# A change to a kernel

A Trainium2 kernel in Tile for eight cores. Each change is traced through the code before it is run; then its result is given, and at the end why.

## The inputs

From the reference program:

~~~python
D_MODEL = 1024
BATCH = 1
SEQ = 512
DEPTH = 2
GRID_W = 64
N_MEM = 256
HEAD_DIM = 64
NA_HEADS = 6
NA_KH = 8
NA_KW = 16
DIL_PAIRS = ((128, 1), (512, 4), (2048, 16))
DIL_HEADS_PER_GROUP = 2
DIL_HEADS = 6
MEM_HEADS = 4
D_A = 384
D_B = 384
D_B_OUT = 128
D_M = 256
N_BRANCH = 3
D_IN = 3 * D_A + 3 * D_B + D_M + N_BRANCH * D_MODEL
D_FF = 2816
CONV_W = 3
Q_BLOCK = 128
RMS_EPS = 1e-6
NEG_INF = -1e30
kernel_name = 'hybrid_na_dilated_mem_encoder'
_drawn_inputs = setup_float32
def setup_float32(seed: int = 0) -> dict:
    key = jax.random.key(0)
    ks = jax.random.split(key, 20)
    f32 = jnp.float32
    def nrm(k, shape, scale):
        return jax.random.normal(k, shape, f32) * scale
    def gain(k, shape):
        return 1.0 + 0.05 * jax.random.normal(k, shape, f32)
    return {
        'x': nrm(ks[0], (BATCH, SEQ, D_MODEL), 1.0),
        'mem': nrm(ks[1], (BATCH, N_MEM, D_MODEL), 1.0),
        'mem_norm_g': gain(ks[2], (D_MODEL,)),
        'g_pre_mix': gain(ks[3], (DEPTH, D_MODEL)),
        'w_in': nrm(ks[4], (DEPTH, D_MODEL, D_IN), D_MODEL ** -0.5),
        'rpb_na': nrm(ks[5], (DEPTH, NA_HEADS, 2 * NA_KH - 1, 2 * NA_KW - 1), 0.5),
        'w_mem_kv': nrm(ks[6], (DEPTH, D_MODEL, 2 * D_M), D_MODEL ** -0.5),
        'b_gate': nrm(ks[7], (DEPTH, N_BRANCH, D_MODEL), 0.1),
        'w_br_a': nrm(ks[8], (DEPTH, D_A, D_MODEL), D_A ** -0.5),
        'w_br_b': nrm(ks[9], (DEPTH, D_B_OUT, D_MODEL), D_B_OUT ** -0.5),
        'w_br_m': nrm(ks[10], (DEPTH, D_M, D_MODEL), D_M ** -0.5),
        'w_out': nrm(ks[11], (DEPTH, D_MODEL, D_MODEL), D_MODEL ** -0.5),
        'g_post_mix': gain(ks[12], (DEPTH, D_MODEL)),
        'g_pre_ffn': gain(ks[13], (DEPTH, D_MODEL)),
        'w_up': nrm(ks[14], (DEPTH, D_MODEL, 2 * D_FF), D_MODEL ** -0.5),
        'conv_w': nrm(ks[15], (DEPTH, CONV_W, 2 * D_FF), CONV_W ** -0.5),
        'conv_b': nrm(ks[16], (DEPTH, 2 * D_FF), 0.02),
        'w_down': nrm(ks[17], (DEPTH, D_FF, D_MODEL), D_FF ** -0.5),
        'g_post_ffn': gain(ks[18], (DEPTH, D_MODEL)),
    }
def setup_float32(seed=0):
    import zlib
    import numpy as np
    out = dict(_drawn_inputs(seed))
    spreads = {}
    factors = {}
    for name, (base, spread) in spreads.items():
        noise = np.random.default_rng([zlib.crc32(name.encode()), seed]).standard_normal(out[name].shape)
        drawn = base * np.exp(spread * noise) if base else spread * noise
        out[name] = __import__('jax').numpy.asarray(drawn.astype(out[name].dtype))
    for name, factor in factors.items():
        out[name] = (out[name] * factor).astype(out[name].dtype)
    return out
def setup_inputs():
    return {k: jnp.asarray(v).astype(jnp.bfloat16) for k, v in setup_float32(0).items()}
~~~

## The kernel

This version passes the check below.

~~~python
import ml_dtypes
import numpy as np
import concourse.bass as bass
from concourse import mybir
BF = mybir.dt.bfloat16
F32 = mybir.dt.float32
ACTF = mybir.ActivationFunctionType
ALU = mybir.AluOpType
D = 1024
S = 512
EPS = 1e-6
NEG = -1e30
FF = 2816
FC = 352
GROUPS = [list(range(8))]
LNEXP = "natural_log_exp_and_others"
EXPTANH = "exp_and_others"
GELU = "gelu_apprx_tanh_and_others"
def input_shard_spec():
    return {"x": (None, ("core_a", "core_b", "hbm"), None)}
def _tables():
    p = np.arange(128)
    a = (p // 64)[:, None, None]
    cq = (p % 64)[:, None, None]
    dr = np.arange(15)[None, :, None]
    ck = np.arange(64)[None, None, :]
    v = (64 * (dr - 7 - a) + ck - cq).astype(np.float32)
    dist = np.abs(v)
    mask = np.zeros((8, 128, 15, 64), np.float32)
    cs = np.clip(cq - 8, 0, 48)
    na = np.where((ck >= cs) & (ck < cs + 16), 0.0, NEG) + np.zeros_like(v)
    mask[0:3] = na
    for g, dil in enumerate((1, 4, 16)):
        ok = (dist <= 64 * dil) & (np.mod(dist, dil) == 0)
        mask[3 + g] = np.where(ok, 0.0, NEG)
    pc = np.zeros((8, 128, 8), np.float32)
    pc[0:6, :, 0] = 1.0
    pc[6:8, :, 1] = 1.0
    for g in range(3):
        for h in range(2):
            pc[3 + g, :, 2 + h] = -(2.0 ** (-8.0 * (2 * g + h + 1) / 6.0))
    pc[0:3, :, 4] = 1.0
    em = np.zeros((8, 2, 128), np.float32)
    for r in range(8):
        em[r, r // 4, (r % 2) * 64:(r % 2) * 64 + 64] = 1.0
    bf = ml_dtypes.bfloat16
    return mask.reshape(8 * 128, 960).astype(bf), pc.reshape(8 * 128, 8), em.reshape(8, 256).astype(bf)
def kernel(tc, ins, outs):
    nc = tc.nc
    mask_np, pc_np, em_np = _tables()
    mask_d = nc.inline_tensor(mask_np, name="masktab")
    pc_d = nc.inline_tensor(pc_np, name="pctab")
    em_d = nc.inline_tensor(em_np, name="emtab")
    id_d = nc.inline_tensor(np.eye(128).astype(ml_dtypes.bfloat16), name="idtab")
    from contextlib import ExitStack
    with ExitStack() as es:
        wp = es.enter_context(tc.sbuf_pool(name="wp", bufs=1))
        cp = es.enter_context(tc.sbuf_pool(name="cp", bufs=1))
        ap = es.enter_context(tc.sbuf_pool(name="ap", bufs=1))
        a2 = es.enter_context(tc.sbuf_pool(name="a2", bufs=2))
        a4 = es.enter_context(tc.sbuf_pool(name="a4", bufs=4))
        a3 = es.enter_context(tc.sbuf_pool(name="a3", bufs=3))
        dp = es.enter_context(tc.tile_pool(name="dp", bufs=1, space=bass.MemoryType.DRAM))
        pm = es.enter_context(tc.psum_pool(name="pm", bufs=4))
        pt = es.enter_context(tc.psum_pool(name="pt", bufs=2))
        pv = es.enter_context(tc.psum_pool(name="pv", bufs=1))
        pg = es.enter_context(tc.psum_pool(name="pg", bufs=1))
        def ptile(pool):
            return pool.tile([128, 512], F32, name={id(pm): "pmt", id(pt): "ptp", id(pv): "pvt", id(pg): "pgt"}[id(pool)])
        def ttile():
            return ptile(pt)[:].bitcast(BF)
        acts, tables = [], []
        def behind(ins, before, why):
            tc.add_manual_dep(ins.ins, before.ins.name, mybir.DependencyInfo(mybir.DependencyClass.NoSync, mybir.DependencyReason.DATA), reason=why)
        loads = []
        def ld(out, in_):
            d = nc.sync.dma_start(out=out, in_=in_)
            if loads:
                behind(d, loads[-1], "load order")
            loads.append(d)
            return d
        def act(*args, **kw):
            a = nc.scalar.activation(*args, **kw)
            if tables:
                behind(a, tables[-1], "table")
            acts.append(a)
            return a
        def table(name):
            t = nc.scalar.preload_act_table_set(name)
            for a in acts:
                behind(t, a, "table")
            if tables and not acts:
                behind(t, tables[-1], "table")
            acts.clear()
            tables.append(t)
        v3 = lambda t: t.rearrange("p (k t) -> p k t", t=64)
        table(LNEXP)
        x_sb = cp.tile([64, D], BF, name="x_sb")
        ld(x_sb[:], ins["x"][0, :, :])
        idb = cp.tile([128, 128], BF, name="idb")
        nc.scalar.dma_start(out=idb[:], in_=id_d[:, :])
        mem_sb = cp.tile([128, 2, D], BF, name="mem_sb")
        ld(mem_sb[:], ins["mem"][0, :, :].rearrange("(a p) d -> p a d", p=128))
        vec0 = cp.tile([24, 128], BF, name="vec0")
        nc.scalar.dma_start(out=vec0[0:16, :], in_=ins["g_pre_mix"][:, :].rearrange("l (k c) -> (l k) c", c=128))
        nc.scalar.dma_start(out=vec0[16:24, :], in_=ins["mem_norm_g"][:].rearrange("(k c) -> k c", c=128))
        vec1 = cp.tile([128, 128], BF, name="vec1")
        nc.gpsimd.memset(vec1[:], 0.0)
        vrows = {"g_post_mix": 0, "g_pre_ffn": 16, "g_post_ffn": 32}
        pid = nc.sync.partition_id()
        third = (pid * 11) // 32
        qcol = pid * 128 + third * 768
        last = (pid + 1) // 8
        L = 64 + 930 * 2 + 64
        zb = cp.tile([64, 64], BF, name="zb")
        nc.gpsimd.memset(zb[:], 0.0)
        scr = dp.tile([64, L], BF, name="scr")
        h0 = (pid % 3) * 2
        def load_rpb(l):
            src = ins["rpb_na"][l, bass.ds(h0, 2), :, :].rearrange("h a b -> (h a b)").unsqueeze(0).to_broadcast([64, 930])
            ld(scr[:, 64 + 930 * l:64 + 930 * (l + 1)], src)
            if l == 1:
                ld(scr[:, L - 64:L], zb[:])
            else:
                ld(scr[:, 0:64], zb[:])
                ld(scr[:, 994:1058], zb[:])
        wqkv, wg, wup, wbr, wout, wmkv, wdn = {}, {}, {}, {}, {}, {}, {}
        def load_qkv(l, after=None):
            t = wp.tile([128, 3, 8, 128], BF, name="wqkv")
            if after is not None:
                after(t[0:1, 0, 0, 0:1])
            for i in range(3):
                if l == 0 and i == 2:
                    break
                ld(t[:, i, :, :], ins["w_in"][l, :, bass.ds(qcol + i * 384, 128)].rearrange("(k p) c -> p k c", p=128))
            wqkv[l] = t
        def load_gates(l):
            t = wp.tile([128, 8, 384], BF, name="wg")
            for j, b in enumerate((0, 2, 1)):
                ld(t[:, :, j * 128:(j + 1) * 128], ins["w_in"][l, :, bass.ds(pid * 128 + 2560 + 1024 * b, 128)].rearrange("(k p) c -> p k c", p=128))
            wg[l] = t
        def load_mid(l, after):
            t = wp.tile([128, 6, D], BF, name="wbr")
            after(t[0:1, 0, 0:1])
            ld(t[:, 0:3, :], ins["w_br_a"][l, :, :].rearrange("(k p) c -> p k c", p=128))
            ld(t[:, 3, :], ins["w_br_b"][l, :, :])
            ld(t[:, 4:6, :], ins["w_br_m"][l, :, :].rearrange("(k p) c -> p k c", p=128))
            wbr[l] = t
            t = wp.tile([128, 8, D], BF, name="wout")
            for j in range(4):
                ld(t[:, 2 * j:2 * j + 2, :], ins["w_out"][l, 256 * j:256 * j + 256, :].rearrange("(k p) c -> p k c", p=128))
            wout[l] = t
        def load_ffn(l, after):
            t = wp.tile([128, 2, 8, FC], BF, name="wup")
            after(t[0:1, 0, 0, 0:1])
            for half in range(2):
                ld(t[:, half, :, :], ins["w_up"][l, :, bass.ds(pid * FC + half * FF, FC)].rearrange("(k p) c -> p k c", p=128))
            wup[l] = t
            t = wp.tile([128, 3, D], BF, name="wdn")
            for j in range(3):
                n = 128 if j < 2 else 96
                ld(t[0:n, j, :], ins["w_down"][l, bass.ds(pid * FC + 128 * j, n), :])
            wdn[l] = t
        def load_mkv(l, halves=(0, 1), after=None):
            if l not in wmkv:
                wmkv[l] = wp.tile([128, 2, 8, 128], BF, name="wmkv")
            t = wmkv[l]
            if after is not None:
                after(t[0:1, 0, 0, 0:1])
            for i in halves:
                ld(t[:, i, :, :], ins["w_mem_kv"][l, :, bass.ds(last * 128 + i * 256, 128)].rearrange("(k p) c -> p k c", p=128))
        load_qkv(0)
        load_rpb(0)
        pc = cp.tile([128, 8], F32, name="pc")
        ld(pc[:], pc_d[bass.ds(pid * 128, 128), :])
        emb = cp.tile([8, 256], BF, name="emb")
        ld(emb[:], em_d[:, :])
        base = scr[:, :]
        rp = cp.tile([128, 2, 15, 64], BF, name="rp")
        nc.gpsimd.memset(rp[:], 0.0)
        def load_rp(l):
            for h in range(2):
                off = 64 + 930 * l + 465 * h + 15
                for a in range(2):
                    skew = bass.AP(tensor=base.tensor, offset=base.offset + off, ap=[[L - 1, 64], [31, 15 - a], [1, 64]])
                    ld(rp[64 * a:64 * a + 64, h, a:15, :], skew)
        eps = cp.tile([128, 1], F32, name="eps")
        nc.vector.memset(eps[:], EPS)
        ones = cp.tile([128, 128], BF, name="ones")
        nc.vector.memset(ones[:], 1.0)
        vi = wp.tile([128, 960], mybir.dt.int32, name="wup")
        nc.gpsimd.iota(vi[:], [[1, 960]], base=-448, channel_multiplier=-1)
        def gexpand(ncols, rows, name, src):
            t = cp.tile([128, ncols, 64], BF, name=name)
            nc.vector.tensor_copy(t[:], src[:, rows:rows + ncols].unsqueeze(2).to_broadcast([128, ncols, 64]))
            return t
        gps = ttile()
        nc.tensor.transpose(gps[:, 0:24], vec0[:], idb[0:24, 0:24])
        mgv = cp.tile([128, 8], F32, name="mgv")
        nc.vector.tensor_copy(mgv[:], gps[:, 16:24])
        gx = {}
        gx["g_pre_mix", 0] = gexpand(8, 0, "gpm0", gps)
        g1 = cp.tile([128, 8], F32, name="g1")
        nc.vector.tensor_copy(g1[:], gps[:, 8:16])
        gx["g_pre_mix", 1] = cp.tile([128, 8, 64], BF, name="gpm1")
        nc.gpsimd.tensor_copy(gx["g_pre_mix", 1][:], g1[:].unsqueeze(2).to_broadcast([128, 8, 64]))
        CH = ((0, 2), (2, 5), (5, 8))
        def warm(n, rhs, late=None):
            ps = ptile(pt)
            for _ in range(n):
                m = nc.tensor.matmul(ps[:, 0:rhs.shape[1]], lhsT=idb[:], rhs=rhs, start=True, stop=True, skip_group_check=True)
                if late is not None:
                    behind(m, late, "idle work")
        def gather(make_h, nwarm=18):
            ev, hs = [], []
            for c, (a, b) in enumerate(CH):
                h = a2.tile([128, (b - a) * 64], BF, name=f"h{c}")
                make_h(a, b, h)
                hs.append(h)
                ev.append(ap.tile([128, b - a, 512], BF, name=f"ev{c}"))
            with tc.collective(replica_groups=GROUPS, shared_outs=[e[:] for e in ev], sems=3) as cc:
                incs = [cc.remote_dma_broadcast_einops(e[:], v3(h[:]), remote_sem=sem, repeat="R p k t -> S p k (R t)") for e, h, sem in zip(ev, hs, cc.sems)]
                for e, inc, sem in zip(ev, incs, cc.sems):
                    cc.wait_inc(sem, inc, acquire=[e[:]])
            def after(region):
                behind(nc.gpsimd.tensor_copy(region, hs[2][0:1, 0:1]), cc.triggers[-1], "load window")
            trig.append(cc.triggers[-1])
            warm(nwarm, hs[0][:, 0:128])
            first_h.append(hs[0])
            def block(k):
                c = next(c for c, (a, b) in enumerate(CH) if a <= k < b)
                return ev[c][:, k - CH[c][0], :]
            return block, after
        sx = cp.tile([64, 1], F32, name="sx")
        junk = cp.tile([64, D], BF, name="junk")
        act(junk[:], x_sb[:], ACTF.Square, accum_out=sx[:])
        act(sx[:], sx[:], ACTF.Ln, bias=eps[0:64, :], scale=1.0 / D)
        xexp = act(sx[:], sx[:], ACTF.Exp, scale=-0.5)
        xs = cp.tile([64, D], BF, name="xs")
        nc.vector.tensor_scalar(xs[:], x_sb[:], sx[:], None, op0=ALU.mult)
        xps = ttile()
        for k in range(8):
            nc.tensor.transpose(xps[:, k * 64:(k + 1) * 64], xs[:, k * 128:(k + 1) * 128], idb[0:64, 0:64])
        def h_first(a, b, h):
            nc.vector.tensor_tensor(v3(h[:]), v3(xps[:, a * 64:b * 64]), gx["g_pre_mix", 0][:, a:b, :], op=ALU.mult)
        first_h, trig = [], []
        hx, after = gather(h_first, 22)
        hs0 = first_h[0]
        mask = cp.tile([128, 960], BF, name="mask")
        load_mkv(0, (0,), after)
        ld(mask[:], mask_d[bass.ds(pid * 128, 128), :])
        load_rp(0)
        load_mkv(0, (1,))
        ld(wqkv[0][:, 2, :, :], ins["w_in"][0, :, bass.ds(qcol + 768, 128)].rearrange("(k p) c -> p k c", p=128))
        load_gates(0)
        memT = cp.tile([128, 8, 256], BF, name="memT")
        mn = wp.tile([128, 2, D], BF, name="wout")
        ms = cp.tile([128, 2], F32, name="ms")
        for a in range(2):
            mj = wp.tile([128, D], BF, name="wbr")
            behind(act(mj[:], mem_sb[:, a, :], ACTF.Square, accum_out=ms[:, a:a + 1]), xexp, "x first")
        act(ms[:], ms[:], ACTF.Ln, bias=eps[:], scale=1.0 / D)
        mexp = act(ms[:], ms[:], ACTF.Exp, scale=-0.5)
        issued = [trig[0]]
        def lda(out, in_):
            d = nc.gpsimd.dma_start(out=out, in_=in_)
            behind(d, issued[-1], "after the exchange")
            issued.append(d)
        pida = nc.gpsimd.partition_id()
        for nm in ("g_post_mix", "g_pre_ffn", "g_post_ffn"):
            lda(out=vec1[vrows[nm]:vrows[nm] + 16, :], in_=ins[nm][:, :].rearrange("l (k c) -> (l k) c", c=128))
        lda(out=vec1[72:78, :], in_=ins["b_gate"][:, :, :].rearrange("l j c -> (l j) c")[:, bass.ds(pida * 128, 128)])
        cw = ins["conv_w"][:, :, :].rearrange("l t (h c) -> (l t h) c", h=2)
        cb = ins["conv_b"][:, :].rearrange("l (h c) -> (l h) c", h=2)
        for k in range(3):
            n = 128 if k < 2 else 96
            lda(out=vec1[78 + 12 * k:90 + 12 * k, 0:n], in_=cw[:, bass.ds(pida * FC + 128 * k, n)])
            lda(out=vec1[114 + 4 * k:118 + 4 * k, 0:n], in_=cb[:, bass.ds(pida * FC + 128 * k, n)])
        first = [None]
        def chain(ins_):
            if first[0] is not None:
                behind(ins_, first[0], "first products")
            first[0] = ins_
            return ins_
        top = [None]
        def topped(ins_):
            if top[0] is not None:
                behind(ins_, top[0], "first products")
            top[0] = ins_
            return ins_
        def project(l, qk, part, wrap):
            for i in range(2):
                for k in range(*part):
                    wrap(nc.tensor.matmul(qk[i][:], lhsT=wqkv[l][:, i, k, :], rhs=hx(k), start=(k == 0), stop=(k == 7)))
        qk0 = [ptile(pm), ptile(pm)]
        for a in range(2):
            nc.vector.tensor_scalar(mn[:, a, :], mem_sb[:, a, :], ms[:, a:a + 1], None, op0=ALU.mult)
        project(0, qk0, CH[0], chain)
        for a in range(2):
            mp = ttile()
            for k in range(8):
                chain(nc.tensor.transpose(mp[:, k * 128:(k + 1) * 128], mn[:, a, k * 128:(k + 1) * 128], idb[:]))
            topped(nc.vector.tensor_tensor(memT[:, :, a * 128:(a + 1) * 128], mp[:].rearrange("p (k t) -> p k t", t=128),
                                           mgv[:].unsqueeze(2).to_broadcast([128, 8, 128]), op=ALU.mult))
        project(0, qk0, CH[1], chain)
        xT = cp.tile([128, 512], F32, name="xT")
        xps2 = ttile()
        for k in range(8):
            chain(nc.tensor.transpose(xps2[:, k * 64:(k + 1) * 64], x_sb[:, k * 128:(k + 1) * 128], idb[0:64, 0:64]))
        act(xT[:], xps2[:, 0:512], ACTF.Copy)
        project(0, qk0, CH[2], chain)
        xg = ap.tile([128, 512], BF, name="xg")
        twos = cp.tile([128, 128], BF, name="twos")
        nc.vector.memset(twos[:], 2.0)
        kTm, vm = {}, {}
        def mem_kv(l, late):
            kTm[l] = cp.tile([128, 2, 256], BF, name="kTm")
            ps = ptile(pt)
            for k in range(8):
                m = nc.tensor.matmul(ps[:, 0:256], lhsT=wmkv[l][:, 0, k, :], rhs=memT[:, k, :], start=(k == 0), stop=(k == 7))
                behind(m, late, "memory after the projections")
            act(kTm[l][:], ps[:, 0:256].unsqueeze(1).to_broadcast([128, 2, 256]), ACTF.Copy, scale=pc[:, 1:2])
            vm[l] = cp.tile([128, 2, 256], BF, name="vm")
            ps = ptile(pt)
            for a in range(2):
                for k in range(8):
                    m = nc.tensor.matmul(ps[:, a * 128:(a + 1) * 128], lhsT=memT[:, k, a * 128:(a + 1) * 128], rhs=wmkv[l][:, 1, k, :], start=(k == 0), stop=(k == 7))
                    behind(m, late, "memory after the projections")
            act(vm[l][:], ps[:, 0:256].unsqueeze(1).to_broadcast([128, 2, 256]), ACTF.Copy, scale=pc[:, 1:2])
        bias = cp.tile([128, 2, 960], F32, name="bias")
        alb = cp.tile([128, 2, 960], F32, name="alb")
        dist = wp.tile([128, 960], F32, name="wdn")
        topped(nc.vector.scalar_tensor_tensor(dist[:], vi[:], -1.0, vi[:], op0=ALU.mult, op1=ALU.max))
        def make_bias(l, h, wrap):
            if l == 0:
                wrap(nc.vector.scalar_tensor_tensor(alb[:, h, :], dist[:], pc[:, 2 + h:3 + h], mask[:], op0=ALU.mult, op1=ALU.add))
            wrap(nc.vector.scalar_tensor_tensor(bias[:, h, :], rp[:, h, :, :].rearrange("p a b -> p (a b)"), pc[:, 4:5], alb[:, h, :], op0=ALU.mult, op1=ALU.add))
        def bc(t, n):
            return t[:].unsqueeze(1).to_broadcast([128, n, 64])
        slast = [None]
        def col_sum(pool, lhsT, blocks):
            ss = ptile(pool)
            parts = [(q, i) for q in blocks for i in range(q.shape[1] // 64)]
            for n, (q, i) in enumerate(parts):
                slast[0] = nc.tensor.matmul(ss[:, 0:64], lhsT=lhsT[:], rhs=q[:, i * 64:(i + 1) * 64], start=(n == 0), stop=(n == len(parts) - 1))
            return ss[:, 0:64]
        def rstd(ss):
            ln = a2.tile([128, 64], F32, name="ln")
            act(ln[:], ss, ACTF.Ln, bias=eps[:], scale=1.0 / D)
            rs = a2.tile([128, 64], F32, name="rs")
            act(rs[:], ln[:], ACTF.Exp, scale=-0.5)
            return rs
        flat = lambda t: t[:].rearrange("p k t -> p (k t)")
        def norms(ys, post, pre, cpool):
            w = 512 // len(ys)
            yg = ap.tile([128, 512], BF, name="yg")
            u = ap.tile([128, 512], BF, name="u")
            sq1, sq2, xy = [], [], []
            for c, y in enumerate(ys):
                s = slice(c * w, (c + 1) * w)
                sq = ap.tile([128, w], BF, name=f"sq{w}_{c}")
                act(sq[:], y, ACTF.Square)
                sq1.append(sq)
                nc.vector.tensor_tensor(yg[:, s], y, flat(gx[post])[:, s], op=ALU.mult)
                sq = ap.tile([128, w], BF, name=f"sg{w}_{c}")
                act(sq[:], yg[:, s], ACTF.Square)
                sq2.append(sq)
                q = ap.tile([128, w], BF, name=f"xy{w}_{c}")
                (nc.vector if c == len(ys) - 1 else nc.gpsimd).tensor_tensor(q[:], xT[:, s], yg[:, s], op=ALU.mult)
                xy.append(q)
            rs = rstd(col_sum(pv, ones, sq1))
            sc, sb = col_sum(cpool, ones, sq2), col_sum(pg, twos, xy)
            warm(16, yg[:, 384:512], slast[0])
            for c in range(2):
                s = slice(c * 256, (c + 1) * 256)
                nc.vector.tensor_tensor(u[:, s], yg[:, s], flat(gx[pre])[:, s], op=ALU.mult)
            ss = a2.tile([128, 64], F32, name="sxx")
            p1 = a2.tile([128, 64], F32, name="p1")
            half = [slice(c * 256, (c + 1) * 256) for c in range(2)]
            scaled = lambda s: nc.vector.tensor_tensor(v3(u[:, s]), v3(u[:, s]), bc(rs, 4), op=ALU.mult)
            ops = [scaled(half[0])]
            ops.append(nc.vector.tensor_tensor(p1[:], sc, rs[:], op=ALU.mult))
            ops.append(nc.vector.tensor_tensor(p1[:], p1[:], sb, op=ALU.add))
            ops.append(nc.vector.tensor_tensor(p1[:], p1[:], rs[:], op=ALU.mult))
            ops.append(nc.vector.tensor_tensor(ss[:], p1[:], sxx[0][:], op=ALU.add))
            ops.append(nc.vector.tensor_scalar(ss[:], ss[:], 0.0, None, op0=ALU.max))
            sxx[0] = ss
            rs2 = rstd(ss[:])
            ops.append(scaled(half[1]))
            ops += [nc.vector.tensor_tensor(u[:, s], u[:, s], xg[:, s], op=ALU.add) for s in half]
            for a, b in zip(ops, ops[1:]):
                behind(b, a, "the sums between")
            make_h = lambda a, b, h: nc.vector.tensor_tensor(v3(h[:]), v3(u[:, a * 64:b * 64]), bc(rs2, b - a), op=ALU.mult)
            def update(nxt):
                t = ap.tile([128, 512], BF, name="t")
                nc.gpsimd.tensor_tensor(v3(t[:]), v3(yg[:]), bc(rs, 8), op=ALU.mult)
                nc.gpsimd.tensor_tensor(xT[:], xT[:], t[:], op=ALU.add)
                if nxt is not None:
                    nc.gpsimd.tensor_tensor(xg[:], xT[:], flat(gx[nxt]), op=ALU.mult)
            return make_h, update
        def last_norm(ys, post, out):
            w = 512 // len(ys)
            yg = ap.tile([128, 512], BF, name="yg")
            sqs = []
            for c, y in enumerate(ys):
                s = slice(c * w, (c + 1) * w)
                sq = ap.tile([128, w], BF, name=f"sq{w}_{c}")
                act(sq[:], y, ACTF.Square)
                sqs.append(sq)
                nc.vector.tensor_tensor(yg[:, s], y, flat(gx[post])[:, s], op=ALU.mult)
            rs = rstd(col_sum(pv, ones, sqs))
            t = ap.tile([128, 512], BF, name="t")
            for c in range(4):
                s = slice(c * 128, (c + 1) * 128)
                nc.vector.tensor_tensor(v3(t[:, s]), v3(yg[:, s]), bc(rs, 2), op=ALU.mult)
                nc.vector.tensor_tensor(out[:, s], xT[:, s], t[:, s], op=ALU.add)
        vec = cp.tile([128, 128], F32, name="vec")
        hb = cp.tile([128, 6], F32, name="hb")
        sxx = []
        def set_up(queue):
            vps = ttile()
            queue("pe", nc.tensor.transpose(vps[:, 0:128], vec1[:], idb[:]))
            queue("dve", nc.vector.tensor_copy(vec[:], vps[:, 0:128]))
            queue("dve", nc.vector.tensor_scalar(hb[:], vec[:, 72:78], 0.5, None, op0=ALU.mult))
            for nm in ("g_post_mix", "g_pre_ffn", "g_post_ffn"):
                for l in range(2):
                    gx[nm, l] = cp.tile([128, 8, 64], BF, name=f"{nm}{l}")
                    nc.gpsimd.tensor_copy(gx[nm, l][:], vec[:, vrows[nm] + 8 * l:vrows[nm] + 8 * l + 8].unsqueeze(2).to_broadcast([128, 8, 64]))
            nc.gpsimd.tensor_tensor(xg[:], xT[:], flat(gx["g_pre_ffn", 0]), op=ALU.mult)
            sqx = ap.tile([128, 512], BF, name="yg")
            act(sqx[:], xT[:], ACTF.Square)
            sx0 = a2.tile([128, 64], F32, name="sxx")
            sp = ptile(pv)
            for k in range(8):
                queue("pe", nc.tensor.matmul(sp[:, 0:64], lhsT=ones[:], rhs=sqx[:, k * 64:(k + 1) * 64], start=(k == 0), stop=(k == 7)))
            queue("dve", nc.vector.tensor_copy(sx0[:], sp[:, 0:64]))
            sxx.append(sx0)
        for l in range(2):
            if l == 1:
                hx, after = gather(make_h)
                update(("g_pre_ffn", 1))
                load_mid(1, after)
            table(EXPTANH)
            if l == 0:
                ps_q, ps_k = qk0
                ps_v = ptile(pm)
                mem_kv(0, first[0])
                load_rpb(1)
                load_mid(0, lambda r: None)
            else:
                ps_q, ps_k, ps_v = ptile(pm), ptile(pm), ptile(pm)
                for part in CH:
                    project(1, (ps_q, ps_k), part, lambda ins_: ins_)
            qT = ap.tile([128, 512], BF, name="qT")
            act(qT[:], ps_q[:], ACTF.Copy, scale=0.125)
            kT = ap.tile([128, 512], BF, name="kT")
            kT_ = nc.vector.scalar_tensor_tensor(kT[:], ps_k[:], pc[:, 0:1], kTm[l][:].rearrange("p a b -> p (a b)"), op0=ALU.mult, op1=ALU.add)
            if l == 0:
                topped(kT_)
                make_bias(0, 0, topped)
            order = {"pe": None, "dve": top[0] if l == 0 else None}
            def queue(eng, ins_):
                if order[eng] is not None:
                    behind(ins_, order[eng], "attention order")
                order[eng] = ins_
            def pe(*args, **kw):
                queue("pe", nc.tensor.matmul(*args, **kw))
            def values(js):
                for j in js:
                    for k in range(8):
                        pe(ps_v[:, j * 128:(j + 1) * 128], lhsT=hx(k)[:, 128 * j:128 * j + 128], rhs=wqkv[l][:, 2, k, :], start=(k == 0), stop=(k == 7))
            negm = ap.tile([128, 4, 2], F32, name="negm")
            den = ap.tile([128, 4, 2], F32, name="den")
            rden = ap.tile([128, 4, 2], F32, name="rden")
            o_ps = ptile(pv)
            mds = ap.tile([8, 512], BF, name="mds")
            oT = ap.tile([128, 512], BF, name="oT")
            gs = ap.tile([128, 8, 2, 64], BF, name="gs")
            gs2 = ap.tile([128, 8, 64], BF, name="gs2")
            md = ap.tile([128, 4, 8], BF, name="md")
            S_, P_, T_ = {}, {}, {}
            def scores(t):
                for h in range(2):
                    hp = slice(64 * h, 64 * h + 64)
                    S_[t, h] = ptile(pm)
                    pe(S_[t, h][:], lhsT=qT[hp, t * 128:(t + 1) * 128], rhs=kT[hp, :], start=True, stop=True)
            def expo(t, h):
                sc = a3.tile([128, 512], F32, name="sc")
                b0 = (7 - 2 * t) * 64
                queue("dve", nc.vector.tensor_tensor_reduce(sc[:], S_[t, h][:], bias[:, h, b0:b0 + 512], scale=-1.0, scalar=3.0e38, op0=ALU.add, op1=ALU.min, accum_out=negm[:, t, h:h + 1]))
                P_[t, h] = a4.tile([128, 512], BF, name="pr")
                act(P_[t, h][:], sc[:], ACTF.Exp, bias=negm[:, t, h:h + 1], scale=-1.0, accum_out=den[:, t, h:h + 1])
            def share(t, h):
                pr = P_[t, h]
                queue("dve", nc.vector.reciprocal(rden[:, t, h:h + 1], den[:, t, h:h + 1]))
                queue("dve", nc.vector.tensor_scalar(pr[:], pr[:], rden[:, t, h:h + 1], None, op0=ALU.mult))
            def turn(t):
                for h in range(2):
                    T_[t, h] = ttile()
                    for k in range(4):
                        queue("pe", nc.tensor.transpose(T_[t, h][:, k * 128:(k + 1) * 128], P_[t, h][:, k * 128:(k + 1) * 128], idb[:]))
            def turned(t):
                for h in range(2):
                    pT = a4.tile([128, 512], BF, name="pT")
                    if h == 0:
                        queue("dve", nc.vector.tensor_copy(pT[:], T_[t, h][:, 0:512]))
                    else:
                        act(pT[:], T_[t, h][:, 0:512], ACTF.Copy)
                    T_[t, h] = pT
            def apply(t):
                for h in range(2):
                    hp = slice(64 * h, 64 * h + 64)
                    for k in range(4):
                        pe(o_ps[hp, t * 128:(t + 1) * 128], lhsT=vS[:, k, hp], rhs=T_[t, h][:, k * 128:(k + 1) * 128], start=(k == 0), stop=(k == 3), skip_group_check=True)
            def gate_products():
                for j in range(3):
                    ps = ptile(pg)
                    for k in range(8):
                        pe(ps[:], lhsT=wg[l][:, k, j * 128:(j + 1) * 128], rhs=hx(k), start=(k == 0), stop=(k == 7))
                        if k == 7:
                            ge = a2.tile([128, 512], F32, name="ge")
                            act(ge[:], ps[:], ACTF.Tanh, bias=hb[:, 3 * l + (0, 2, 1)[j]:3 * l + (0, 2, 1)[j] + 1], scale=0.5)
                            nc.gpsimd.tensor_scalar(gs[:, :, j, :] if j < 2 else gs2[:], v3(ge[:]), 0.5, 0.5, op0=ALU.mult, op1=ALU.add)
                        yield
            products = gate_products()
            def gates(n):
                for _ in range(n):
                    next(products, None)
            def stats():
                for i, (src, sgn) in enumerate(((negm, -1.0), (den, 1.0))):
                    hi = md[:, :, 4 * i:4 * i + 2]
                    queue("dve", nc.vector.tensor_scalar(hi, src[:], sgn, None, op0=ALU.mult))
                    queue("dve", nc.vector.scalar_tensor_tensor(md[:, :, 4 * i + 2:4 * i + 4], src[:], sgn, hi, op0=ALU.mult, op1=ALU.subtract))
            if l:
                values((0, 1))
            scores(0)
            if l == 0:
                values((0, 1))
            expo(0, 0)
            if l == 0:
                make_bias(0, 1, lambda ins_: queue("dve", ins_))
            expo(0, 1)
            share(0, 0)
            values((2, 3))
            vS = ap.tile([128, 4, 128], BF, name="vS")
            queue("dve", nc.vector.scalar_tensor_tensor(vS[:].rearrange("p a b -> p (a b)"), ps_v[:], pc[:, 0:1], vm[l][:].rearrange("p a b -> p (a b)"), op0=ALU.mult, op1=ALU.add))
            share(0, 1)
            slots = iter((0, 0, 0, 8, 8, 4) if l == 0 else (4, 4, 0, 4, 4, 4))
            gates(next(slots))
            scores(1)
            if l == 0:
                set_up(queue)
            expo(1, 0)
            expo(1, 1)
            share(1, 0)
            scores(2)
            gates(next(slots))
            turn(0)
            turned(0)
            expo(2, 0)
            share(1, 1)
            scores(3)
            apply(0)
            expo(2, 1)
            share(2, 0)
            gates(next(slots))
            turn(1)
            turned(1)
            expo(3, 0)
            share(2, 1)
            gates(next(slots))
            apply(1)
            expo(3, 1)
            share(3, 0)
            turn(2)
            turned(2)
            share(3, 1)
            stats()
            gates(next(slots))
            apply(2)
            gr = ap.tile([128, 8, 2, 64], BF, name="gr")
            gr2 = ap.tile([128, 8, 64], BF, name="gr2")
            mr = ap.tile([8, 8, 64], BF, name="mr")
            orv = ap.tile([128, 8, 64], BF, name="orv")
            send = dict(rearrange="R p S f -> S p R f")
            with tc.collective(replica_groups=GROUPS, shared_outs=[gr[:], gr2[:], mr[:], orv[:]], sems=4) as cc:
                i0 = cc.remote_dma_broadcast_einops(gr[:].rearrange("p r j t -> p r (j t)"), gs[:].rearrange("p r j t -> p r (j t)"), remote_sem=cc.sems[0], **send)
                turn(3)
                turned(3)
                mp = ttile()
                for t in range(4):
                    queue("pe", nc.tensor.transpose(mp[0:8, t * 128:(t + 1) * 128], md[:, t, :], idb[:]))
                queue("dve", nc.vector.tensor_copy(mds[:], mp[0:8, 0:512]))
                i1 = cc.remote_dma_broadcast_einops(mr[:], mds[:].rearrange("p (s t) -> p s t", t=64), remote_sem=cc.sems[1], **send)
                queue("dve", nc.vector.tensor_copy(oT[:, 0:384], o_ps[:, 0:384]))
                gates(next(slots))
                apply(3)
                queue("dve", nc.vector.tensor_copy(oT[:, 384:512], o_ps[:, 384:512]))
                i2 = cc.remote_dma_broadcast_einops(orv[:], oT[:].rearrange("p (s t) -> p s t", t=64), remote_sem=cc.sems[2], **send)
                cc.wait_inc(cc.sems[1], i1, acquire=[mr[:]])
                mdp = ptile(pt)
                for i in range(2):
                    pe(mdp[:, i * 192:(i + 1) * 192], lhsT=emb[:, i * 128:(i + 1) * 128], rhs=mr[:, 3:6, :], start=True, stop=True)
                gates(24)
                i3 = cc.remote_dma_broadcast_einops(gr2[:], gs2[:], remote_sem=cc.sems[3], **send)
                cc.wait_inc(cc.sems[0], i0, acquire=[gr[:]])
                cc.wait_inc(cc.sems[2], i2, acquire=[orv[:]])
                cc.wait_inc(cc.sems[3], i3, acquire=[gr2[:]])
            def after_o(region):
                behind(nc.gpsimd.tensor_copy(region, gs2[0:1, 7, 0:1]), cc.triggers[-1], "load window")
            load_ffn(l, after_o)
            dv = lambda ins_: queue("dve", ins_)
            mx = ap.tile([128, 64], F32, name="mx")
            dv(nc.vector.tensor_reduce(mx[:], mdp[:, 0:192].rearrange("p (g t) -> p t g", t=64), axis=mybir.AxisListType.X, op=ALU.max))
            ew = ap.tile([128, 3, 64], F32, name="ew")
            dv(nc.vector.tensor_tensor(ew[:], v3(mdp[:, 0:192]), bc(mx, 3), op=ALU.subtract))
            act(ew[:], ew[:], ACTF.Exp)
            dv(nc.vector.tensor_tensor(ew[:], ew[:], v3(mdp[:, 192:384]), op=ALU.mult))
            sw = ap.tile([128, 64], F32, name="sw")
            dv(nc.vector.tensor_tensor(sw[:], ew[:, 0, :], ew[:, 1, :], op=ALU.add))
            ob = ap.tile([128, 3, 64], F32, name="ob")
            dv(nc.vector.tensor_tensor(ob[:], ew[:], orv[:, 3:6, :], op=ALU.mult))
            dv(nc.vector.tensor_tensor(sw[:], sw[:], ew[:, 2, :], op=ALU.add))
            dv(nc.vector.tensor_tensor(ob[:, 0, :], ob[:, 0, :], ob[:, 1, :], op=ALU.add))
            dv(nc.vector.reciprocal(sw[:], sw[:]))
            dv(nc.vector.tensor_tensor(ob[:, 0, :], ob[:, 0, :], ob[:, 2, :], op=ALU.add))
            od = ap.tile([128, 64], BF, name="od")
            dv(nc.vector.tensor_tensor(od[:], ob[:, 0, :], sw[:], op=ALU.mult))
            srcs = {0: [(k, orv[:, k, :]) for k in range(3)], 2: [(4, orv[:, 6, :]), (5, orv[:, 7, :])], 1: [(3, od[:])]}
            mg = ap.tile([128, 512], BF, name="mg")
            brp = {b: ptile(pm) for b in (0, 2, 1)}
            ms_ = {}
            def branch(b):
                for i, (kt, r) in enumerate(srcs[b]):
                    for n in range(8):
                        pe(brp[b][:, n * 64:(n + 1) * 64], lhsT=wbr[l][:, kt, n * 128:(n + 1) * 128], rhs=r,
                           start=(i == 0 and n == 0), stop=(i == len(srcs[b]) - 1), skip_group_check=True)
            for b in (0, 2):
                branch(b)
                ms_[b] = ap.tile([128, 512], BF, name=f"m{b}")
                act(ms_[b][:], brp[b][:], ACTF.Copy)
            table(LNEXP)
            idle = orv[:, 0:2, :].rearrange("p r t -> p (r t)")
            warm(10, idle, order["pe"])
            branch(1)
            warm(30, idle, order["pe"])
            for b in (0, 2):
                dv(nc.vector.tensor_tensor(v3(ms_[b][:]), v3(ms_[b][:]), gr[:, :, b // 2, :], op=ALU.mult))
            dv(nc.vector.tensor_tensor(mg[:], ms_[0][:], ms_[2][:], op=ALU.add))
            for c in range(2):
                s = slice(c * 256, (c + 1) * 256)
                dv(nc.vector.tensor_tensor(v3(ms_[0][:, s]), v3(brp[1][:, s]), gr2[:, 4 * c:4 * c + 4, :], op=ALU.mult))
                dv(nc.vector.tensor_tensor(mg[:, s], mg[:, s], ms_[0][:, s], op=ALU.add))
            ys = [ptile(pm), ptile(pt)]
            for ks, ns in ((range(4), range(8)), (range(4, 8), range(4)), (range(4, 8), range(4, 8))):
                for k in ks:
                    for n in ns:
                        nc.tensor.matmul(ys[n // 4][:, n % 4 * 64:(n % 4 + 1) * 64], lhsT=wout[l][:, k, n * 128:(n + 1) * 128], rhs=mg[:, k * 64:(k + 1) * 64],
                                         start=(k == 0 and n % 4 == 0), stop=(k == 7), skip_group_check=True)
            make_h, update = norms([y[:, 0:256] for y in ys], ("g_post_mix", l), ("g_pre_ffn", l), pm)
            hx, after = gather(make_h)
            update(("g_pre_mix", 1) if l == 0 else None)
            table(GELU)
            if l == 0:
                after(rp[0:1, 0, 0, 0:1])
                load_rp(1)
                load_mkv(1)
                for h in range(2):
                    make_bias(1, h, lambda ins_: ins_)
                load_qkv(1)
                load_gates(1)
            fs = []
            for j in range(3):
                n = 128 if j < 2 else 96
                us = [a2.tile([128, 512], F32, name=f"u{half}") for half in range(2)]
                ga = a2.tile([128, 512], BF, name="ga")
                f = ap.tile([128, 512], BF, name=f"f{j}")
                for a0, b0 in ((0, 512),) if j < 2 else ((0, 256), (256, 512)):
                    a, b = max(a0 - 1, 0), min(b0 + 1, 512)
                    pss = [ptile(pm)[:, 0:b - a] for _ in range(2)]
                    for ks, half in [(r, half) for r in CH for half in range(2)] if j == 0 else [((0, 8), half) for half in range(2)]:
                        for k in range(*ks):
                            nc.tensor.matmul(pss[half][0:n, :], lhsT=wup[l][:, half, k, j * 128:j * 128 + n], rhs=hx(k)[:, a:b], start=(k == 0), stop=(k == 7))
                    for half in range(2):
                        ps, u = pss[half], us[half]
                        wc = [78 + 12 * j + (l * 3 + tap) * 2 + half for tap in range(3)]
                        bcol = 114 + 4 * j + l * 2 + half
                        act(u[0:n, a0:b0], ps[0:n, a0 - a:b0 - a], ACTF.Identity, bias=vec[0:n, bcol:bcol + 1], scale=vec[0:n, wc[1]:wc[1] + 1])
                        lo, hi = max(a0, 1), min(b0, 511)
                        nc.vector.scalar_tensor_tensor(u[0:n, lo:b0], ps[0:n, lo - 1 - a:b0 - 1 - a], vec[0:n, wc[0]:wc[0] + 1], u[0:n, lo:b0], op0=ALU.mult, op1=ALU.add)
                        nc.vector.scalar_tensor_tensor(u[0:n, a0:hi], ps[0:n, a0 + 1 - a:hi + 1 - a], vec[0:n, wc[2]:wc[2] + 1], u[0:n, a0:hi], op0=ALU.mult, op1=ALU.add)
                    act(ga[0:n, a0:b0], us[0][0:n, a0:b0], ACTF.Gelu_apprx_tanh)
                    nc.vector.tensor_tensor(f[0:n, a0:b0], ga[0:n, a0:b0], us[1][0:n, a0:b0], op=ALU.mult)
                fs.append(f)
            table(LNEXP)
            dps = [None] * 8
            dlast = [None]
            def down(m, js):
                for j in js:
                    n = 128 if j < 2 else 96
                    d = nc.tensor.matmul(dps[m][:], lhsT=wdn[l][0:n, j, m * 128:(m + 1) * 128], rhs=fs[j][0:n, :], start=(j == 0), stop=(j == 2))
                    if dlast[0] is not None:
                        behind(d, dlast[0], "order of the parts")
                    dlast[0] = d
            rv = [ap.tile([128, 8, 128], BF, name=f"rv{c}") for c in range(4)]
            pa = [ap.tile([128, 8, 2, 64], BF, name=f"pa{c}") for c in range(4)]
            with tc.collective(replica_groups=GROUPS, shared_outs=[r[:] for r in rv], sems=4) as cc:
                incs = []
                pools = (pt, pt, pv, pg, pm, pm, pm, pm)
                def send_part(m):
                    down(m, (2,))
                    c, i = m // 2, m % 2
                    src = v3(dps[m][:])
                    if i == 0:
                        nc.vector.tensor_copy(pa[c][:, :, i, :], src)
                    else:
                        act(pa[c][:, :, i, :], src, ACTF.Copy)
                        incs.append(cc.remote_dma_broadcast_einops(rv[c][:], pa[c][:].rearrange("p s n t -> p s (n t)"), remote_sem=cc.sems[c], rearrange="R p S f -> S p R f"))
                def start(m):
                    dps[m] = ptile(pools[m])
                    down(m, (0, 1))
                for m in range(6):
                    start(m)
                for m in range(8):
                    send_part(m)
                    if m in (1, 3):
                        start(6 + m // 2)
                for c in range(4):
                    cc.wait_inc(cc.sems[c], incs[c], acquire=[rv[c][:]])
            if l == 0:
                mem_kv(1, dlast[0])
            yb = []
            for c in range(4):
                ps = ptile(pm)
                for r in range(8):
                    nc.tensor.matmul(ps[:, 0:128], lhsT=idb[:], rhs=rv[c][:, r, :], start=(r == 0), stop=(r == 7))
                yb.append(ps[:, 0:128])
            if l == 0:
                make_h, update = norms(yb, ("g_post_ffn", 0), ("g_pre_mix", 1), pt)
            else:
                xo = ap.tile([128, 512], BF, name="xo")
                last_norm(yb, ("g_post_ffn", 1), xo)
        oall = [wp.tile([64, 8, 256], BF, name=nm) for nm in ("wout", "wbr", "wup", "wg")]
        ow = []
        for q in range(4):
            ps = ttile()
            for k in range(2):
                nc.tensor.transpose(ps[0:64, k * 128:(k + 1) * 128], xo[:, (q * 2 + k) * 64:(q * 2 + k + 1) * 64], idb[:])
            o = ap.tile([64, 256], BF, name=f"ow{q}")
            if q % 2:
                act(o[:], ps[0:64, 0:256], ACTF.Copy)
            else:
                nc.vector.tensor_copy(o[:], ps[0:64, 0:256])
            ow.append(o)
        with tc.collective(replica_groups=GROUPS, shared_outs=[o[:] for o in oall], sems=4) as cc:
            incs = [cc.remote_dma_broadcast_einops(oall[q][:], ow[q][:], remote_sem=cc.sems[q], repeat="R p f -> S p R f") for q in range(4)]
            for q in range(4):
                cc.wait_inc(cc.sems[q], incs[q], acquire=[oall[q][:]])
        for q in range(4):
            ld(outs[0][0, :, q * 256:(q + 1) * 256].rearrange("(r t) d -> t r d", t=64), oall[q][:])
~~~

## The check

Each version is built for the chip and then run in the instruction-level simulator with its race detector on. The run must end, and the outputs must be finite and agree with the reference within bounds. A version can fail by a data race, a semaphore race, a deadlock, NaN or inf, wrong values, a read of memory that it has not written, or a refusal by the build. The simulator fills memory that was never written with NaN and refuses most reads of bytes that still belong to an earlier tile. Tile gives a tile its slot at its first write; tiles of one tag take their slots in the order in which the code first writes them, while other ready work may be reordered; a deadlock over slots is found when the kernel is built. The race detector takes semaphore waits and drains, with what follows from them, as order. Queue order serves between TensorE's matmuls and transposes, except in the row-tile case below; on another engine it does not order a compute instruction's write after an earlier compute instruction's read, whatever the distance. It also counts as data races, when nothing orders them, two engines on one PSUM bank and 32-partition quadrant, reads included; two matmuls from different row tiles of one tiling mode into one bank and quadrant; and two Pool instructions in which different Q7 cores both read or both write the same 16 partitions, the cores being counted from each operand's start partition. A wait on an engine's compute instruction covers its earlier compute instructions. Most reads of SBUF or PSUM bytes last written under another tensor's name are refused, padding included.

## Change 1, to the kernel above

~~~diff
--- before.py
+++ after.py
@@ -205,8 +205,8 @@
         gx["g_pre_mix", 1] = cp.tile([128, 8, 64], BF, name="gpm1")
         nc.gpsimd.tensor_copy(gx["g_pre_mix", 1][:], g1[:].unsqueeze(2).to_broadcast([128, 8, 64]))
         CH = ((0, 2), (2, 5), (5, 8))
-        def warm(n, rhs, late=None):
-            ps = ptile(pt)
+        def warm(n, rhs, late=None, pool=pt):
+            ps = ptile(pool)
             for _ in range(n):
                 m = nc.tensor.matmul(ps[:, 0:rhs.shape[1]], lhsT=idb[:], rhs=rhs, start=True, stop=True, skip_group_check=True)
                 if late is not None:
@@ -240,7 +240,8 @@
         nc.vector.tensor_scalar(xs[:], x_sb[:], sx[:], None, op0=ALU.mult)
         xps = ttile()
         for k in range(8):
-            nc.tensor.transpose(xps[:, k * 64:(k + 1) * 64], xs[:, k * 128:(k + 1) * 128], idb[0:64, 0:64])
+            xlast = nc.tensor.transpose(xps[:, k * 64:(k + 1) * 64], xs[:, k * 128:(k + 1) * 128], idb[0:64, 0:64])
+        warm(7, idb[:], xlast, pm)
         def h_first(a, b, h):
             nc.vector.tensor_tensor(v3(h[:]), v3(xps[:, a * 64:b * 64]), gx["g_pre_mix", 0][:, a:b, :], op=ALU.mult)
         first_h, trig = [], []
@@ -267,9 +268,10 @@
             behind(d, issued[-1], "after the exchange")
             issued.append(d)
         pida = nc.gpsimd.partition_id()
+        bg = cp.tile([6, 128], BF, name="bg")
+        lda(out=bg[:], in_=ins["b_gate"][:, :, :].rearrange("l j c -> (l j) c")[:, bass.ds(pida * 128, 128)])
         for nm in ("g_post_mix", "g_pre_ffn", "g_post_ffn"):
             lda(out=vec1[vrows[nm]:vrows[nm] + 16, :], in_=ins[nm][:, :].rearrange("l (k c) -> (l k) c", c=128))
-        lda(out=vec1[72:78, :], in_=ins["b_gate"][:, :, :].rearrange("l j c -> (l j) c")[:, bass.ds(pida * 128, 128)])
         cw = ins["conv_w"][:, :, :].rearrange("l t (h c) -> (l t h) c", h=2)
         cb = ins["conv_b"][:, :].rearrange("l (h c) -> (l h) c", h=2)
         for k in range(3):
@@ -292,6 +294,10 @@
             for i in range(2):
                 for k in range(*part):
                     wrap(nc.tensor.matmul(qk[i][:], lhsT=wqkv[l][:, i, k, :], rhs=hx(k), start=(k == 0), stop=(k == 7)))
+        bias = cp.tile([128, 2, 960], F32, name="bias")
+        alb = cp.tile([128, 2, 960], F32, name="alb")
+        dist = wp.tile([128, 960], F32, name="wdn")
+        topped(nc.vector.scalar_tensor_tensor(dist[:], vi[:], -1.0, vi[:], op0=ALU.mult, op1=ALU.max))
         qk0 = [ptile(pm), ptile(pm)]
         for a in range(2):
             nc.vector.tensor_scalar(mn[:, a, :], mem_sb[:, a, :], ms[:, a:a + 1], None, op0=ALU.mult)
@@ -303,10 +309,19 @@
             topped(nc.vector.tensor_tensor(memT[:, :, a * 128:(a + 1) * 128], mp[:].rearrange("p (k t) -> p k t", t=128),
                                            mgv[:].unsqueeze(2).to_broadcast([128, 8, 128]), op=ALU.mult))
         project(0, qk0, CH[1], chain)
+        for h, (eng, wrap) in enumerate(((nc.vector, topped), (nc.gpsimd, lambda ins_: ins_))):
+            for c in range(1 if h == 0 else 2):
+                s = slice(0, 960) if h == 0 else slice(480 * c, 480 * c + 480)
+                if h == 0:
+                    wrap(eng.scalar_tensor_tensor(alb[:, h, s], dist[:, s], pc[:, 2 + h:3 + h], mask[:, s], op0=ALU.mult, op1=ALU.add))
+                else:
+                    eng.tensor_scalar(alb[:, h, s], dist[:, s], pc[:, 2 + h:3 + h], None, op0=ALU.mult)
+                    eng.tensor_tensor(alb[:, h, s], alb[:, h, s], mask[:, s], op=ALU.add)
         xT = cp.tile([128, 512], F32, name="xT")
         xps2 = ttile()
         for k in range(8):
             chain(nc.tensor.transpose(xps2[:, k * 64:(k + 1) * 64], x_sb[:, k * 128:(k + 1) * 128], idb[0:64, 0:64]))
+        table(EXPTANH)
         act(xT[:], xps2[:, 0:512], ACTF.Copy)
         project(0, qk0, CH[2], chain)
         xg = ap.tile([128, 512], BF, name="xg")
@@ -327,13 +342,7 @@
                     m = nc.tensor.matmul(ps[:, a * 128:(a + 1) * 128], lhsT=memT[:, k, a * 128:(a + 1) * 128], rhs=wmkv[l][:, 1, k, :], start=(k == 0), stop=(k == 7))
                     behind(m, late, "memory after the projections")
             act(vm[l][:], ps[:, 0:256].unsqueeze(1).to_broadcast([128, 2, 256]), ACTF.Copy, scale=pc[:, 1:2])
-        bias = cp.tile([128, 2, 960], F32, name="bias")
-        alb = cp.tile([128, 2, 960], F32, name="alb")
-        dist = wp.tile([128, 960], F32, name="wdn")
-        topped(nc.vector.scalar_tensor_tensor(dist[:], vi[:], -1.0, vi[:], op0=ALU.mult, op1=ALU.max))
         def make_bias(l, h, wrap):
-            if l == 0:
-                wrap(nc.vector.scalar_tensor_tensor(alb[:, h, :], dist[:], pc[:, 2 + h:3 + h], mask[:], op0=ALU.mult, op1=ALU.add))
             wrap(nc.vector.scalar_tensor_tensor(bias[:, h, :], rp[:, h, :, :].rearrange("p a b -> p (a b)"), pc[:, 4:5], alb[:, h, :], op0=ALU.mult, op1=ALU.add))
         def bc(t, n):
             return t[:].unsqueeze(1).to_broadcast([128, n, 64])
@@ -421,7 +430,6 @@
             vps = ttile()
             queue("pe", nc.tensor.transpose(vps[:, 0:128], vec1[:], idb[:]))
             queue("dve", nc.vector.tensor_copy(vec[:], vps[:, 0:128]))
-            queue("dve", nc.vector.tensor_scalar(hb[:], vec[:, 72:78], 0.5, None, op0=ALU.mult))
             for nm in ("g_post_mix", "g_pre_ffn", "g_post_ffn"):
                 for l in range(2):
                     gx[nm, l] = cp.tile([128, 8, 64], BF, name=f"{nm}{l}")
@@ -430,7 +438,7 @@
             sqx = ap.tile([128, 512], BF, name="yg")
             act(sqx[:], xT[:], ACTF.Square)
             sx0 = a2.tile([128, 64], F32, name="sxx")
-            sp = ptile(pv)
+            sp = ptile(pt)
             for k in range(8):
                 queue("pe", nc.tensor.matmul(sp[:, 0:64], lhsT=ones[:], rhs=sqx[:, k * 64:(k + 1) * 64], start=(k == 0), stop=(k == 7)))
             queue("dve", nc.vector.tensor_copy(sx0[:], sp[:, 0:64]))
@@ -440,7 +448,7 @@
                 hx, after = gather(make_h)
                 update(("g_pre_ffn", 1))
                 load_mid(1, after)
-            table(EXPTANH)
+                table(EXPTANH)
             if l == 0:
                 ps_q, ps_k = qk0
                 ps_v = ptile(pm)
@@ -536,8 +544,12 @@
             scores(0)
             if l == 0:
                 values((0, 1))
+            if l == 0:
+                bps = ttile()
+                queue("pe", nc.tensor.transpose(bps[:, 0:6], bg[:], idb[0:6, 0:6]))
             expo(0, 0)
             if l == 0:
+                queue("dve", nc.vector.tensor_scalar(hb[:], bps[:, 0:6], 0.5, None, op0=ALU.mult))
                 make_bias(0, 1, lambda ins_: queue("dve", ins_))
             expo(0, 1)
             share(0, 0)
@@ -545,11 +557,9 @@
             vS = ap.tile([128, 4, 128], BF, name="vS")
             queue("dve", nc.vector.scalar_tensor_tensor(vS[:].rearrange("p a b -> p (a b)"), ps_v[:], pc[:, 0:1], vm[l][:].rearrange("p a b -> p (a b)"), op0=ALU.mult, op1=ALU.add))
             share(0, 1)
-            slots = iter((0, 0, 0, 8, 8, 4) if l == 0 else (4, 4, 0, 4, 4, 4))
+            slots = iter((0, 4, 4, 4, 4, 4) if l == 0 else (4, 4, 0, 4, 4, 4))
             gates(next(slots))
             scores(1)
-            if l == 0:
-                set_up(queue)
             expo(1, 0)
             expo(1, 1)
             share(1, 0)
@@ -561,6 +571,8 @@
             share(1, 1)
             scores(3)
             apply(0)
+            if l == 0:
+                set_up(queue)
             expo(2, 1)
             share(2, 0)
             gates(next(slots))
~~~

### Trace

1. The hunks in order.
 - `warm` gains `pool=pt`.
 - `xlast` keeps the last x transpose, then `warm(7, idb[:], xlast, pm)` takes one "pmt" slot.
 - New tile `bg` [6,128] BF in cp takes the b_gate DMA. vec1 rows 72:78 lose theirs.
 - `bias`, `alb`, `dist` and the `dist` op move ahead of `qk0`.
 - `alb` is now built after `project(0, qk0, CH[1], chain)`: half 0 on DVE, half 1 on Pool in two 480-column pieces.
 - `table(EXPTANH)` for l=0 moves before the xT copy, and the later call becomes l=1 only.
 - `make_bias` loses its alb part, and set_up loses its hb line.
 - `sp` moves from pv to pt.
 - `bps` (pt) transposes bg, and DVE writes hb from it.
 - The l=0 slots become (0,4,4,4,4,4).
 - `set_up(queue)` moves from after scores(1) to after apply(0).

2. The warm products. Operands are idb [128,128] bf16 on both sides, and the output is 128 fp32 columns of one bank. idb is wholly written by its DMA. pm has four slots: warm takes one, qk0 two, ps_v one, so S_[0,0] is the fifth tile. Can that fifth tile stall for ever? The warm tile has no reader and is released after its last matmul. ps_q and ps_k are released by the qT and kT ops, which feed scores anyway. A successor written by TensorE follows the warm matmuls in queue order; the Trainium skill's page on PSUM says matmuls start and complete in program order. The warm matmuls span all rows, so they are not one row tile of a tiled mode. `late` is an earlier PE instruction, so that edge points backwards. Closed.

3. bg and hb. The DMA writes all six rows of bg: (l j) = 2*3 = 6, 128 columns, the source slice unchanged. The transpose takes in [6,128], identity idb[0:6,0:6], output bps[:, 0:6] bf16, an even count at the start of a bank, so each pair fills an aligned word. DVE reads `bps[:, 0:6]`, all written, and writes hb [128,6] F32. The Tanh bias column is 3*l + (0, 2, 1)[j], at most 5. Column order matches the old vec[:, 72:78]. hb is traced in expo(0,0)'s neighbourhood; the first gate step with l=0 is the second slot, after scores(2), and its Tanh comes at k == 7. The writer precedes the reader.

4. vec1 rows 72:78. Does the transpose of vec1 now read unwritten bytes? `nc.gpsimd.memset(vec1[:], 0.0)` covers the whole tile. The remaining DMAs write 0:48 and 78:126, and vec columns 72:78 have no reader left. Closed by the memset.

5. The dist move. vi (tag wup) is written by iota before; dist (tag wdn, 3840 B inside a 6144 B slot) is written once. Its readers are now one DVE op and two Pool ops, all traced before load_ffn(0) writes wdn[0] into the slot, whose release therefore covers both engines. wup's next writer is `after_o`'s copy, after vi's only reader. The `topped` chain runs dist, memT 0, memT 1, alb 0, kT, bias 0. memT needs PE transposes that do not depend on dist, and alb 0 needs mask and pc. The mask load waits on the load chain and on a Pool copy behind the exchange's trigger, none of which needs a later DVE op. No cycle.

6. alb half 1 on Pool. The first piece covers columns 0:480 and the second 480:960, so 960 in all. `eng.tensor_scalar(alb, dist, pc[:, 3:4], None, mult)` then adds mask in place. All operands are SBUF and start at partition 0, so core k keeps its own 16 partitions and no two cores meet. The passing code already runs Pool tensor_tensor with F32 and BF inputs (`xT` with `yg`). The [P,1] scalar is an F32 pointer; the Trainium skill does not say that Pool refuses one. The value is dist*slope + mask in fp32, as before, and -1e30 stays finite. mask depends on an earlier Pool copy, so the alb ops follow that copy in any valid order. The reader is the bias op of `make_bias(0, 1, ...)` on DVE, across engines through a tracked tile, so Tile puts a wait there. Halves h=0 and h=1 do not overlap. For l=1 `alb` is simply read again; nothing overwrites it.

7. The table. `acts` then holds the x and memory Square, Ln and Exp activations, all traced before, so the load comes behind them. Later l=0 activations are Copy, Exp, Tanh and set_up's Square, which followed EXPTANH in the old order too; only the xT Copy changes sides, and the Trainium skill's page on activation LUTs lists copy among the fillers of every set. With l=1 the call still follows `update`. Closed.

8. set_up after apply(0). o_ps now takes the single pv slot at apply(0) and is held until the last oT copy. Would sp block there? sp is `ptile(pt)`, so no. The pt order is mem_kv's two tiles, bps, T_[0,0], T_[0,1], vps, sp, T_[1,0], T_[1,1]. With two slots, vps and sp need T_[0,*] released by turned(0); apply(0) ahead on PE already needs both pT copies. T_[1,*] needs the vec and sx0 copies, queued on DVE ahead of expo(2,1). sx0 waits on sp, sp on sqx, sqx on xT alone, so nothing later feeds back. bps needs a slot from mem_kv's kTm copy, which kT, hence scores(0), requires. No cycle.

9. What set_up feeds: gx, xg, sxx and vec are first read in norms and the FFN, after the attention. sqx is still the first writer under tag "yg". vec no longer feeds hb, so gates ahead of set_up read nothing unwritten.

10. The slots. Sums before the gr broadcast: 0+4+4+4+4 = 16, so j=0 and j=1 finish and all of gs is written. The sixth gives 20, and gates(24) drains the last four before gs2 is sent. There are six `next(slots)` calls and six entries. pg is used by no other tile in the interval, and set_up's matmuls between gate steps go to other banks, so the open accumulation group keeps its bits.

11. Space: bg adds 256 B. Summed pools come to about 205.5 KB against roughly 213 KB, a margin over 5 KiB.

12. The riskiest new accesses are sp in pt beside the live o_ps, closed by `sp = ptile(pt)` and the release of T_[0,*], and the Pool-written alb half, closed by the tracked wait before bias h=1. No suspicion stayed open; the forecast is a pass.

Verdict before the run: it passes the check (chance of passing: 90 in 100).

### Result

The version passed the check.

## Why change 1 passed

A near version deadlocked:

~~~text
concourse.bass_interp.DeadlockException: Deadlock detected!
Tile pvt_523 (needed by I-524, InstMatmult from kernel.py::443) is waiting for a slot of tag 'pvt' (without tag= or offset=, a tile's tag is its name) of pool 'pv' (bufs=1); all of that tag's slots are held by pvt_389.
If the tiles on a line above must be live at the same time, raise bufs= for their tag or give some of them another tag.
Core 0, ins I-525, InstMatmult from kernel.py::443 deadlocked waiting for instruction I-524, InstMatmult from kernel.py::443 to start in instruction I-525
[cut]
~~~

From that version to this one:

~~~diff
--- before.py
+++ after.py
@@ -439,5 +439,5 @@
             act(sqx[:], xT[:], ACTF.Square)
             sx0 = a2.tile([128, 64], F32, name="sxx")
-            sp = ptile(pv)
+            sp = ptile(pt)
             for k in range(8):
                 queue("pe", nc.tensor.matmul(sp[:, 0:64], lhsT=ones[:], rhs=sqx[:, k * 64:(k + 1) * 64], start=(k == 0), stop=(k == 7)))
~~~

The most fragile point is the move of `set_up(queue)` to after `apply(0)`. `o_ps = ptile(pv)` takes its slot at its first write, in `apply(0)`, and pv has `bufs=1`. It keeps that slot until `oT[:, 384:512]` is copied, after `apply(3)`. The `sp` matmuls go through `queue("pe", ...)`, so `apply(1)` to `apply(3)` stand behind them. With `sp` in pv, `sp` waits for `o_ps`, whose last writes wait for `sp`.

The near version shows this. `pvt_523`, needed by matmul I-524, waits for a slot held by `pvt_389`. The message does not name the variables. By the hunk header, line 443 is the `sp` matmul, so `pvt_523` is `sp`. `o_ps` is the only pv tile written before it, so `pvt_389` is `o_ps`. By the stated check, a deadlock over slots is found when the kernel is built.

`sp = ptile(pt)` removes the cycle. Both pt slots are freed by `turned(0)`, whose copies `apply(0)` already needs. `sx0` then frees `sp` before T_[1,*] needs the slot.

In the kernel before the change `sp` also stood in pv. There `set_up` ran after `scores(1)`, before `apply(0)`, so `sp` took and released the slot first.

That a tile gets its slot at its first write is in the stated check. That the slot is freed only after every access is how Tile makes its releases; the message shows only that the slot was still held.

The trace in hindsight. The forecast was right, and by the real cause: step 8 asked whether `sp` would block on the slot held by `o_ps` and closed it with `sp` being `ptile(pt)`. Step 9 is false where it says gx and vec are "first read in norms and the FFN": `set_up` itself reads vec in the six `gx` copies and `gx["g_pre_ffn", 0]` in the `xg` product. Each follows its writer, so nothing turns on it. Step 2 is false where it counts `ps_v` before S_[0,0]: in layer 0 `scores(0)` stands ahead of `values((0, 1))`, so by first write S_[0,0] is the fourth pm tile, S_[0,1] the fifth and `ps_v` the sixth. The slots they wait for are still those of the warm tile and of `ps_q` and `ps_k`, so the verdict does not change. The result also settles, for the simulator, step 6's doubt about a pointer scalar on Pool; a chip run is not shown. No step rested on left-out lines.

To carry over. When a block moves past the first write of a tile in a one-slot pool, check whether the block takes a tile of that same tag and whether the holder's remaining writes are queued behind it.
